# A change to a kernel

A Trainium2 kernel in raw Bass. Each change is traced through the code before it is run; then its result is given, and at the end why.

## The inputs

From the reference program:

~~~python
D_MODEL = 1024
BATCH = 1
SEQ = 512
DEPTH = 1
GRID_W = 64
CTX_LEN = 256
RMS_EPS = 1e-6
D_MIX = 2 * D_MODEL
HEAD_DIM = 64
SSD_WIDTH = D_MIX // 2
SSD_HEADS = SSD_WIDTH // HEAD_DIM
SSD_GROUPS = 4
SSD_HPG = SSD_HEADS // SSD_GROUPS
SSD_STATE = 128
SSD_CONV = 5
SSD_CHUNK = 128
SSD_CONV_DIM = SSD_WIDTH + 2 * SSD_GROUPS * SSD_STATE
HY_WIDTH = D_MIX - SSD_WIDTH
HY_HEADS = HY_WIDTH // HEAD_DIM
HY_ORDER = 2
HY_SHORT = 3
HY_EMB = 33
HY_BANDS = (HY_EMB - 1) // 2
HY_HIDDEN = 64
HY_TARGET = 1e-2
HY_FAST_DECAY = 0.3
HY_SLOW_DECAY = 1.5
HY_MAX_DECAY = math.log(HY_TARGET) / HY_FAST_DECAY
HY_MIN_DECAY = math.log(HY_TARGET) / HY_SLOW_DECAY
PEER_HEADS = 8
PEER_KEYS = 128
PEER_EXPERTS = PEER_KEYS * PEER_KEYS
PEER_TOPK = 16
PEER_DKEY = 256
PEER_BLOCK = 128
OFF_XBC = SSD_WIDTH
OFF_DT = OFF_XBC + SSD_CONV_DIM
OFF_HY = OFF_DT + 2 * SSD_HEADS
D_IN_PROJ = OFF_HY + (HY_ORDER + 1) * HY_WIDTH
DEPTH_2 = 2
N_EVEN = (DEPTH_2 + 1) // 2
N_ODD = DEPTH_2 // 2
def setup_inputs(seed=0):
    out = dict(first_inputs(seed))
    for name, value in second_inputs(seed + 1).items():
        if name != "x":
            out[name + "_2"] = value
    return out
def setup_inputs(seed=0):
    import zlib
    import numpy as np
    out = dict(_drawn_inputs(seed))
    spreads = {}
    factors = {'ssd_d': 2.803}
    for name, (base, spread) in spreads.items():
        noise = np.random.default_rng([zlib.crc32(name.encode()), seed]).standard_normal(out[name].shape)
        drawn = base * np.exp(spread * noise) if base else spread * noise
        out[name] = jnp.asarray(drawn.astype(out[name].dtype))
    for name, factor in factors.items():
        out[name] = (out[name] * factor).astype(out[name].dtype)
    return out
~~~

## The kernel

This version passes the check below. Parts that the changes do not touch are left out, as marked.

~~~python
import concourse.bass as bass
from concourse import mybir
from contextlib import ExitStack
import numpy as np
F32 = mybir.dt.float32
F32R = mybir.dt.float32r
U32 = mybir.dt.uint32
ALU = mybir.AluOpType
ACT = mybir.ActivationFunctionType
AX = mybir.AxisListType
NEG = -3.0e38
ALPHA = 4.0 ** 0.25
class Signals:
    def __init__(self, nc, ctx):
        self.nc, self.ctx = nc, ctx
        self.sems, self.place, self.n, self.dry = {}, {}, {}, True
    def sem(self, who):
        if who not in self.sems:
            self.sems[who] = self.ctx.enter_context(self.nc.semaphore("s_" + who))
        return self.sems[who]
    def on(self, who, *key):
        self.n[who] = self.n.get(who, 0) + 1
        self.mark(who, *key)
        return self.sem(who), 1
    def dma(self, who, *key):
        self.n[who] = self.n.get(who, 0) + 16
        self.mark(who, *key)
        return self.sem(who), 16
    def mark(self, who, *key):
        if key:
            now = (who, self.n.get(who, 0))
            assert (self.dry and self.place.get(key, now) == now) or self.place[key] == now, key
            self.place[key] = now
    def at(self, *key):
        if self.dry and key not in self.place:
            return None, 0
        who, n = self.place[key]
        return self.sem(who), n
    def last(self, who):
        return self.sem(who), self.n.get(who, 0)
# ... lines 41 to 43 left out
    def instruction(self, *args, **kw):
        return self
# ... lines 46 to 52 stand in the diff
    ("sinf", 2), ("hy_fb", 16), ("hy_norm", 8), ("norm2", 8), ("final_norm", 8), ("ln_g", 48), ("ln_b", 48),
    ("rg_cw", 16), ("rg_cb", 4), ("rg_ba", 4), ("rg_bx", 4), ("rg_lam", 4), ("ml_cw", 32), ("ml_cb", 8),
# ... lines 55 to 60 left out
    at, out = 0, {}
# ... lines 62 to 68 left out
def stream_order():
    out = [("w_mod", 0, 16), ("w_in", 0, 16), ("w_mod", 16, 32), ("w_in", 16, 32), ("w_out", 0, 16), ("wq", 0, 16),
           ("pu", 0, 128), ("pv", 0, 128)]
    out += [("f1i0", 0, 44), ("f1o0", 0, 22), ("ev", 0, 8), ("ev", 16, 8), *(("ev", 8 + i // 2 + 4 * (i % 2), 1) for i in range(8)), ("evo", 0, 8), ("f2i0", 0, 44), ("f2o0", 0, 22)]
    out += [("f1i1", 0, 44), ("f1o1", 0, 22), ("od", 0, 25), ("pause", 0, 3), ("odo", 0, 8), ("f2i1", 0, 44), ("f2o1", 0, 22)]
    return out
class Program:
    def __init__(self, nc, T, ctx):
        self.nc, self.T = nc, T
        self.S = Signals(nc, ctx)
        self.size = 53100
        self.at0 = (nc.sbuf_base + 63) // 64 * 64
        self.A = nc.alloc_sbuf_tensor_at("A", [128, self.size], F32, offset=self.at0)
        self.rounded = {}
        self.PS = [ctx.enter_context(nc.psum_tensor(f"ps{i}", [128, 512], F32)) for i in range(8)]
        self.top = 0
        self.st0 = self.al(1024 * RS)
        self.wr0 = self.al(2048 * RW)
        self.prm0 = self.al(NPRM)
        self.cst0 = self.al(NCST)
# ... lines 89 to 94 left out
        self.units = [(n, i + j) for n, i, m in stream_order() for j in range(m)]
        wq = max(u for u, x in enumerate(self.units) if x[0] == "wq")
        self.rest = self.units.index(("pause", 0))
        self.lo_of = ["g" if wq + RW < u <= wq + RW + UT or u == 16 else "v" for u in range(len(self.units))]
# ... lines 99 to 102 left out
        self.bank_of, self.before = {}, {}
# ... lines 104 to 109 left out
    def al(self, n):
        at = self.top
        self.top += (n + 7) // 8 * 8
        assert self.top <= self.size, (self.top, self.size)
        return at
    def v(self, at, n):
        return self.A[:, at:at + n]
    def vr(self, at, n):
        if (at, n) not in self.rounded:
            self.rounded[at, n] = self.nc.alloc_sbuf_tensor_at(f"r{len(self.rounded)}", [128, n], F32R, offset=self.at0 + 4 * at)
        return self.rounded[at, n][:, :]
    def prm(self, name, k=0, n=1):
        return self.v(self.prm0 + PRM[name][0] + k, n)
    def cst(self, name, k=0, n=None):
        at, m = CST[name]
        return self.v(self.cst0 + at + k, m if n is None else n)
    def H(self, k):
        return self.v(self.HX + 512 * k, 512)
# ... lines 128 to 131 left out
    def pair(self, at, nt, w=512):
# ... lines 133 to 145 left out
    def end(self, who, stage):
        self.S.mark(who, who, "end", stage)
    def after(self, e, who, stage):
        for o in "tvag":
            if o != who:
                e.wait_ge(*self.S.at(o, "end", stage))
    def take(self, who, K):
        c = self.cur[who]
        self.cur[who] = c + K
        return range(c // 8, (c + K) // 8)
    def load(self, s, u):
# ... lines 157 to 172 stand in the diff
    def weights_s(self, s, K):
        for u in self.take("s", K):
            self.load(s, u + RS)
    def weights_a(self, a, K):
        for u in self.take("a", K):
            self.hi(a, u + RW)
    def weights_v(self, v, K):
        for u in self.take("v", K):
            self.lo(v, "v", u + RW)
    def weights_g(self, g, K):
        for u in self.take("g", K):
            self.lo(g, "g", u + RW)
    def group(self, t, outs, rhss, K, *key, need=None, k0=0, first=True, final=True):
        S = self.S
        for k in range(k0, K):
            u, j = divmod(self.cur["t"], 8)
            self.cur["t"] += 1
            at = self.wr0 + 2048 * (u % RW)
            hi, lo = (self.vr(at + a, 1024)[:, 128 * j:128 * j + 128] for a in (0, 1024))
            if j == 0:
                t.wait_ge(*S.at("lo", u))
# ... lines 194 to 208 left out
    def part_hi(self, a, src, at, n, *key):
        a.activation(self.vr(at, n), src, ACT.Copy).then_inc(*self.S.on("a", *key))
    def part_lo(self, e, who, src, at, lo, n, *key):
        e.tensor_tensor(self.vr(lo, n), src, self.vr(at, n).bitcast(F32), ALU.subtract).then_inc(*self.S.on(who, *key))
    def rms_a(self, a, srcs, n, wk, tag, need):
        S = self.S
        for k, s in enumerate(srcs):
# ... lines 216 to 219 left out
            a.activation(self.v(wk + 512 * (k % 2), n), s, ACT.Square).then_inc(*S.on("a", "sq", tag, k))
    def rms_t(self, t, nt, n, wk, tag, b, mat="ones"):
        S = self.S
        for k in range(nt):
            t.wait_ge(*S.at("sq", tag, k))
            t.matmul(self.PS[b][:, 0:n], self.cst(mat), self.v(wk + 512 * (k % 2), n), start=k == 0, stop=k == nt - 1).then_inc(*S.on("t", "sqsum", tag, k))
    def rstd_v(self, v, nt, n, scale, eps, out, tag, b):
        S = self.S
# ... lines 228 to 230 left out
        S = self.S
# ... lines 232 to 234 left out
        S = self.S
        v.wait_ge(*S.at("root", tag))
        v.reciprocal(out, out).then_inc(*S.on("v", "rstd", tag))
    def apply_v(self, v, srcs, dsts, n, gains, r, tag, parts, shifted=True):
        S, nt = self.S, len(srcs)
# ... lines 240 to 247 left out
        S, nt = self.S, len(dsts)
# ... lines 249 to 251 left out
    def apply_a(self, a, dsts, n, shifts, tag, parts):
        S = self.S
        for k in range(len(dsts)):
            a.wait_ge(*S.at("scaled", tag, k))
            if shifts is not None:
                a.activation(dsts[k], dsts[k], ACT.Identity, bias=shifts[k], scale=1.0).then_inc(*S.on("a", "shifted", tag, k))
# ... lines 258 to 262 left out
    def norm_sums_g(self, g, tag, res, wk, mean):
        S = self.S
        q, d = self.v(wk, 512), self.v(wk + 1536, 512)
        if mean:
            g.wait_ge(*S.at(*res[1]))
            g.tensor_tensor(d, self.H(0), self.H(1), ALU.add).then_inc(*S.on("g"))
            for k in (2, 3):
                g.wait_ge(*S.at(*res[k]))
                g.wait_ge(*S.last("g"))
                g.tensor_tensor(d, d, self.H(k), ALU.add).then_inc(*S.on("g", "four", tag, k))
        for k in range(1, 7):
            if mean and k == 5:
                g.wait_ge(*S.at("four mean", tag))
                g.wait_ge(*S.at(*res[5]))
                g.tensor_tensor(d, self.H(4), self.H(5), ALU.add).then_inc(*S.on("g"))
            if mean and k == 6:
                g.wait_ge(*S.at(*res[6]))
                g.wait_ge(*S.last("g"))
                g.tensor_tensor(d, d, self.H(6), ALU.add).then_inc(*S.on("g", "sum", tag))
            g.wait_ge(*S.at("sq", tag, k))
            if k > 1:
                g.wait_ge(*S.at("sq sum", tag, k - 1))
            g.tensor_tensor(q, q, self.v(wk + 512 * (1 + k % 2), 512), ALU.add).then_inc(*S.on("g", "sq sum", tag, k))
    def norm_square_a(self, a, tag, k, need, wk):
        S = self.S
        a.wait_ge(*S.at(*need))
        if k >= 3:
            a.wait_ge(*S.at("sq sum", tag, k - 2))
# ... lines 291 to 294 left out
        S = self.S
# ... lines 296 to 298 left out
        S = self.S
# ... lines 300 to 306 left out
        S = self.S
# ... lines 308 to 314 left out
        S = self.S
# ... lines 316 to 330 left out
        S = self.S
# ... lines 332 to 335 left out
    def norm_apply_v(self, v, tag, last, dsts, gains, eps, banks, mean, parts):
        S = self.S
# ... lines 338 to 341 left out
        if mean:
# ... lines 343 to 348 left out
            v.wait_ge(*S.at("sq column", tag))
            v.wait_ge(*S.last("v"))
            v.scalar_tensor_tensor(out=var, in0=qcol[:, 0:4], scalar=1.0 / 1024, in1=nm, op0=ALU.mult, op1=ALU.add).then_inc(*S.on("v", "var", tag))
        else:
            v.wait_ge(*S.at("sq column", tag))
# ... lines 354 to 361 left out
        for k in range(8):
            if mean:
                v.wait_ge(*S.at("centred", tag, k))
            v.scalar_tensor_tensor(out=dsts[k], in0=self.H(k), scalar=gains[k], in1=self.PS[banks[2]][:, :], op0=ALU.mult, op1=ALU.mult).then_inc(*S.on("v", "scaled", tag, k))
# ... lines 366 to 370 left out
    def norm_apply_a(self, a, tag, dsts, shifts, parts):
        S = self.S
        for k in range(8):
# ... lines 374 to 377 left out
            if parts is not None:
                a.activation(self.vr(parts + 512 * k, 512), dsts[k], ACT.Identity, bias=shifts[k], scale=1.0).then_inc(*S.on("a"))
                a.wait_ge(*S.last("a"))
            a.activation(dsts[k], dsts[k], ACT.Identity, bias=shifts[k], scale=1.0).then_inc(*S.on("a", "whole", tag, k))
    def norm_parts_g(self, g, tag, dsts, parts):
        S = self.S
# ... lines 384 to 386 left out
    def group_pair(self, t, outs, rhs, keys, need):
        S = self.S
        u0 = self.cur["t"] // 8
        self.cur["t"] += 16
        for k in range(8):
            t.wait_ge(*S.at(*need[k]))
            for i in range(2):
                at = self.wr0 + 2048 * ((u0 + i) % RW)
                hi, lo = (self.vr(at + x, 1024)[:, 128 * k:128 * k + 128] for x in (0, 1024))
                if k == 0:
                    t.wait_ge(*S.at("lo", u0 + i))
# ... lines 398 to 405 left out
    def part_t(self, t, u, out, rhs, ks, *key, need=None, start=0, stop=7):
        S = self.S
        t.wait_ge(*S.at("lo", u))
        at = self.wr0 + 2048 * (u % RW)
        for k in ks:
            hi, lo = (self.vr(at + x, 1024)[:, 128 * (k % 8):128 * (k % 8) + 128] for x in (0, 1024))
# ... lines 412 to 421 left out
        S = self.S
# ... lines 423 to 425 left out
    def softplus_v(self, v, x, e, w, p, tag, parts=(0, 1, 2)):
        S = self.S
        on, last = S.on, S.last
# ... lines 429 to 450 left out
    def lay_first(self):
        self.top = self.base
        L = self.L1 = Area()
        L.CHX = self.al(4096)
        L.mark = self.top
        L.CHB, L.CHC = self.al(3072), self.al(2048)
        L.XTOK, L.BTOK, L.XDF, L.HS = self.al(6144), self.al(3072), self.al(4096), self.al(8192)
        L.WKB = self.al(2048)
        L.DT, L.AA, L.AC, L.DTE, L.ET, L.DW, L.S1, L.S2, L.S3 = (self.al(192) for _ in range(9))
        L.WDT = self.al(256)
        L.SCM, L.ROW, L.AL = self.al(16), self.al(1024), self.al(32)
        L.XN, L.XC, L.WK, L.SQ = L.HS, L.CHB, self.HX, L.HS
# ... lines 463 to 477 stand in the diff
                S.mark("t", "used", u)
        if k == 7:
# ... lines 480 to 503 stand in the diff
                               op0=ALU.add, op1=ALU.mult).then_inc(*S.on("v", "modcol", i))
    def pre_s(self, s):
        s.dma_start(self.v(self.prm0, NPRM), self.T["prm"]).then_inc(*self.S.dma("prm", "prm"))
        for u in range(RS):
            self.load(s, u)
        for n in range(4):
            self.weights_s(s, 32)
    def pre_t(self, t):
        S, L = self.S, self.L1
        t.wait_ge(*S.at("silu c"))
# ... lines 514 to 520 stand in the diff
                t.matmul(self.PS[0][:, :], self.cst("ones"), self.v(L.SQ, 512), start=True, stop=True).then_inc(*S.on("t", "sqsum", "x", 0))
                t.wait_ge(*S.at("squares", "ctx"))
                t.matmul(self.PS[1][:, 0:256], self.cst("ones"), self.v(L.SQ + 4096, 256), start=True, stop=True).then_inc(*S.on("t", "sqsum", "ctx", 0))
                for i in range(2):
# ... lines 525 to 531 stand in the diff
        self.end("t", "pre")
    def pre_a(self, a):
        S, L, T = self.S, self.L1, self.T
        a.dma_start(self.v(self.HX, 4096).rearrange("p (k t) -> p k t", k=8), T["xT"].rearrange("(k p) t -> p k t", p=128)).then_inc(*S.dma("x", "x"))
# ... lines 536 to 553 stand in the diff
            x = self.v(L.CHX + 512 * k, 512)
            a.wait_ge(*S.at("scaled", "x", k))
            a.activation(self.vr(L.XN + 512 * k, 512), x, ACT.Identity, bias=self.mod(0, k), scale=1.0).then_inc(*S.on("a"))
            a.wait_ge(*S.last("a"))
            a.activation(x, x, ACT.Identity, bias=self.mod(0, k), scale=1.0).then_inc(*S.on("a", "shifted", "x", k))
        for k in range(8):
            x, shift = self.v(L.BTOK + 256 * k, 256), self.v(self.MOD + 48 + k, 1)
            a.wait_ge(*S.at("scaled", "ctx", k))
            a.activation(self.vr(L.WKB + 256 * k, 256), x, ACT.Identity, bias=shift, scale=1.0).then_inc(*S.on("a"))
            a.wait_ge(*S.last("a"))
            a.activation(x, x, ACT.Identity, bias=shift, scale=1.0).then_inc(*S.on("a", "shifted", "ctx", k))
# ... lines 565 to 589 stand in the diff
            for i, at in ((0, 8), (1, 56)):
                v.scalar_tensor_tensor(out=self.v(self.COL + 8 * i + 4 * h, 4), in0=self.v(self.MOD + at + 4 * h, 4), scalar=1.0, in1=self.prm("norm1", 4 * h, 4),
                                       op0=ALU.add, op1=ALU.mult).then_inc(*S.on("v", "modcol half", i, h))
            v.wait_ge(*S.last("v"))
# ... lines 594 to 604 stand in the diff
            if k in (4, 6, 8):
                self.pre_lo_v(v, k - 2)
            if k == 5:
                self.weights_v(v, 8)
        for k in range(8):
            v.scalar_tensor_tensor(out=self.v(L.BTOK + 256 * k, 256), in0=self.v(L.XC + 256 * k, 256), scalar=self.col(1, k), in1=r2, op0=ALU.mult, op1=ALU.mult).then_inc(*S.on("v", "scaled", "ctx", k))
        self.end("v", "pre")
    def scaled_v(self, v, k, r1):
        S, L = self.S, self.L1
        v.scalar_tensor_tensor(out=self.v(L.CHX + 512 * k, 512), in0=self.H(k), scalar=self.col(0, k), in1=r1, op0=ALU.mult, op1=ALU.mult).then_inc(*S.on("v", "scaled", "x", k))
    def pre_lo_v(self, v, k):
        S, L = self.S, self.L1
        v.wait_ge(*S.at("shifted", "x", k))
        self.part_lo(v, "v", self.v(L.CHX + 512 * k, 512), L.XN + 512 * k, L.XN + 4096 + 512 * k, 512, "nlo", "x", k)
    def pre_g(self, g):
        S, L, T = self.S, self.L1, self.T
        g.dma_start(self.v(self.cst0, NCST), T["cst"]).then_inc(*S.dma("cst", "cst"))
        g.dma_start(self.v(L.XC, 2048).rearrange("p (k t) -> p k t", k=8), T["ctxT"].rearrange("(k p) t -> p k t", p=128)).then_inc(*S.dma("ctx", "ctx"))
        g.dma_start(self.v(L.WDT, 256), T["w_dt"]).then_inc(*S.dma("wdt", "wdt"))
        q = self.v(L.SQ + 4096, 256)
        for k in range(1, 8):
            g.wait_ge(*S.at("ctx sq", k))
            if k > 1:
                g.wait_ge(*S.last("g"))
            g.tensor_tensor(q, q, self.v(L.SQ + 4096 + 256 * k, 256), ALU.add).then_inc(*S.on("g"))
# ... lines 630 to 635 left out
        for k in range(8):
            g.wait_ge(*S.at("shifted", "ctx", k))
# ... lines 638 to 640 left out
        S, L = self.S, self.L1
# ... lines 642 to 645 left out
    def conv_t(self, t):
        S, L, PS = self.S, self.L1, self.PS
        u0 = self.cur["t"] // 8
        self.cur["t"] += 16
        xn, ctx = self.pair(L.XN, 8), lambda k: (self.vr(L.WKB + 256 * k, 256), self.vr(L.XDF + 2048 + 256 * k, 256))
        for rhs, name, b, n in ((xn, "x", 0, 512), (ctx, "ctx", 2, 256)):
            for k in range(8):
                t.wait_ge(*S.at("nlo", name, k))
                for i in range(2):
                    at = self.wr0 + 2048 * ((u0 + i) % RW)
                    hi, lo = (self.vr(at + x, 1024)[:, 128 * k:128 * k + 128] for x in (0, 1024))
                    if k == 0:
                        t.wait_ge(*S.at("lo", u0 + i))
                    xh, xl = rhs(k)
                    t.matmul(PS[b + i][:, 0:n], hi, xh, start=k == 0, stop=False)
                    t.matmul(PS[b + i][:, 0:n], hi, xl, start=False, stop=False)
                    m = t.matmul(PS[b + i][:, 0:n], lo, xh, start=False, stop=k == 7)
                    if k == 7 and b == 2:
                        m.then_inc(*S.on("t", "used", u0 + i))
# ... lines 665 to 671 stand in the diff
        m.then_inc(*S.on("t", "dt"))
        self.totok_t(t, 0)
        for o in range(2, 16):
            outs, rhss = [PS[o % 2][:, 0:512]], [xn]
            if o < 12:
                outs, rhss = outs + [PS[2 + o % 2][:, 0:256]], rhss + [ctx]
# ... lines 678 to 692 left out
        L = self.L1
# ... lines 694 to 699 left out
        S = self.S
# ... lines 701 to 713 left out
        S, L = self.S, self.L1
        b, b2 = 4 + 2 * (o % 2), 5 + 2 * (o % 2)
        dst, w, at = (L.XTOK, 1024, 128 * o) if o < 8 else (L.BTOK, 512, 128 * (o - 8))
# ... lines 717 to 720 left out
    def conv_v(self, v):
        S, L, PS = self.S, self.L1, self.PS
# ... lines 723 to 730 left out
        for o in range(16):
            self.weights_v(v, 8)
            if o == 14:
# ... lines 734 to 737 left out
                v.tensor_tensor(self.v(L.DTE, 192), PS[5][:, 0:192], self.v(L.AC, 192), ALU.subtract).then_inc(*S.on("v", "to end"))
# ... lines 739 to 744 left out
            v.tensor_scalar(self.v(ab, n), self.v(pb, n), self.prm("ssd_cw", o), self.prm("ssd_cb", o), ALU.mult, ALU.add).then_inc(*S.on("v"))
# ... lines 746 to 752 left out
            if o == 1:
                v.wait_ge(*S.at("dt"))
                v.tensor_tensor(d3, PS[7][:, 0:192].rearrange("p (c h) -> p c h", c=6), row6(self.prm("dt_bias", 0, 32)), ALU.add).then_inc(*S.on("v", "dt biased"))
# ... lines 756 to 763 left out
    def conv_a(self, a):
        S, L, PS = self.S, self.L1, self.PS
# ... lines 766 to 768 left out
        for o in range(16):
# ... lines 770 to 775 left out
            a.activation(self.v(pb + 2, 512), PS[o % 2][:, 0:512], ACT.Copy).then_inc(*S.on("a"))
            if o < 12:
                a.activation(self.v(pb + 518, 256), PS[2 + o % 2][:, 0:256], ACT.Copy).then_inc(*S.on("a"))
# ... lines 779 to 806 left out
    def states_g(self, g):
        S, L = self.S, self.L1
# ... lines 809 to 812 left out
        for n, (d, c) in enumerate(self.WALK):
            if n >= 2:
                g.wait_ge(*S.at("state mm", n - 2))
            g.tensor_tensor(self.v(L.WKB + 1024 * (n % 2), 1024).rearrange("p (h q) -> p h q", h=16),
                            self.v(L.XTOK + 1024 * c, 1024).rearrange("p (h q) -> p h q", h=16),
                            self.v(L.DW + 32 * c + 16 * d, 16).unsqueeze(2).to_broadcast([128, 16, 64]), ALU.mult).then_inc(*S.on("g", "xw", n))
        self.end("g", "states")
        for c in (2, 1):
            x = self.v(L.XTOK + 1024 * c, 1024).rearrange("p (h q) -> p h q", h=16)
            g.wait_ge(*S.at("xdf", c))
            g.tensor_tensor(x, x, self.v(L.DT + 32 * c + 16, 16).unsqueeze(2).to_broadcast([128, 16, 64]), ALU.mult).then_inc(*S.on("g", "xd", c))
    def states_t(self, t):
        S, L = self.S, self.L1
        t.wait_ge(*S.at("conv in", 15))
        for n, (d, c) in enumerate(self.WALK):
# ... lines 828 to 834 left out
            for g in range(3 * n, 3 * n + 3) if n < 8 else ():
                if g == 16:
                    t.wait_ge(*S.at("modrow", 4))
                self.modmm_t(t, 4 + g // 8, 6 + g // 8 % 2, range(g % 8, g % 8 + 1))
            if n in (5, 7):
                self.modtr_t(t, (n + 3) // 2, 4 + (n + 3) // 2 % 2)
        self.end("t", "states")
# ... lines 842 to 849 stand in the diff
            for q in range(2):
                o, ps = self.v(dst + 512 * q, 512), self.PS[2 * (n % 2) + q][:, :]
# ... lines 852 to 856 left out
                e = self.v(L.ET + 32 * c + 16 * d + 8 * q, 8).unsqueeze(2).to_broadcast([128, 8, 64])
# ... lines 858 to 862 left out
            S.mark("v", "state", n)
            if n in (3, 6, 8):
# ... lines 865 to 870 stand in the diff
        for h in range(16):
            a.activation(self.v(dst + 1024 * c + 64 * h, 64), self.v(L.XTOK + 1024 * c + 64 * h, 64), ACT.Copy, scale=self.v(L.DT + 32 * c + 16 * d + h, 1)).then_inc(*self.S.on("a"))
        self.S.mark("a", key, c)
# ... lines 874 to 887 stand in the diff
            self.weights_s(s, 32)
    def prod_s(self, s):
        S, L = self.S, self.L1
# ... lines 891 to 901 left out
    def prod_t(self, t):
        S, L, PS = self.S, self.L1, self.PS
        for o in range(8):
            g = o // 2
            if o < 5 and o != 1:
                t.wait_ge(*S.at("modrow", 6 + o))
                self.modmm_t(t, 7 + o, 6)
            if o < 6:
                if o:
                    t.wait_ge(*S.at("modset", 5 + o))
                self.modtr_t(t, 6 + o, 7)
            if o % 2 == 0:
                if g:
                    t.wait_ge(*S.at("cbm", g - 1))
                else:
                    t.wait_ge(*S.at("state", 9))
                    t.wait_ge(*S.at("modset", 5))
# ... lines 919 to 921 left out
            for h in (2 * o, 2 * o + 1):
                for d in range(2):
                    n = 2 * h + d
                    if n == 3:
                        t.wait_ge(*S.at("modrow", 7))
                        self.modmm_t(t, 8, 6)
# ... lines 928 to 930 left out
                    for c in range(4):
                        m = t.matmul(PS[3 + n % 3][:, 128 * c:128 * c + 128], self.v(L.AA + 32 * c + 16 * d + h, 1).to_broadcast([128, 128]),
                                     self.cst(("triF", "triB")[d]), start=True, stop=True)
                    m.then_inc(*S.on("t", "sums", n))
# ... lines 935 to 940 stand in the diff
        if hh == 0 and o >= 2:
# ... lines 942 to 956 left out
    def prod_a(self, a):
        S, L, PS = self.S, self.L1, self.PS
# ... lines 959 to 966 stand in the diff
                if n >= 4:
                    a.wait_ge(*S.at("products", n // 2 - 2))
# ... lines 969 to 974 stand in the diff
            if k == 6:
                a.wait_ge(*S.at("queries", 31))
            self.part_hi(a, self.v(L.XR[k], 512), L.XN2 + 512 * k, 512, "xn hi", k)
    def prod_v(self, v):
        S, L, PS = self.S, self.L1, self.PS
# ... lines 980 to 987 stand in the diff
            if o % 2 == 0:
                v.wait_ge(*S.at("cb", g))
# ... lines 990 to 992 left out
                for d in range(2):
                    cb = self.v(L.WKB + 1024 * (g % 2) + 512 * d, 512).rearrange("p (c t) -> p c t", c=4)
                    v.tensor_tensor(cb, PS[2][:, :].rearrange("p (c t) -> p c t", c=4),
                                    self.cst(("triF", "triB")[d]).unsqueeze(1).to_broadcast([128, 4, 128]), ALU.mult).then_inc(*S.on("v", "cbm d", g, d))
                S.mark("v", "cbm", g)
            for h in (2 * o, 2 * o + 1):
                for d in range(2):
# ... lines 1000 to 1004 left out
                    for c in range(4):
# ... lines 1006 to 1011 stand in the diff
                if h and h % 2 == 0:
# ... lines 1013 to 1023 left out
    def y_v(self, v, o):
        S, L = self.S, self.L1
        y = self.v(L.CHX + 512 * o, 512)
        v.wait_ge(*S.at("products", 2 * o + 1))
        v.scalar_tensor_tensor(out=y, in0=y, scalar=self.prm("ssd_d", o), in1=self.PS[o % 2][:, :], op0=ALU.mult, op1=ALU.add).then_inc(*S.on("v", "y", o))
    def prod_g(self, g):
        S, L = self.S, self.L1
# ... lines 1031 to 1047 left out
        S, L = self.S, self.L1
        for o in range(8):
            self.weights_s(s, 8)
    def gate_lo(self, e, who, k):
        S, L = self.S, self.L1
        e.wait_ge(*S.at("xn hi", k))
# ... lines 1054 to 1059 left out
        S, L, PS = self.S, self.L1, self.PS
# ... lines 1061 to 1076 left out
        S, L, PS = self.S, self.L1, self.PS
# ... lines 1078 to 1097 left out
        S, L = self.S, self.L1
# ... lines 1099 to 1114 left out
    def gate_scale_v(self, v, q):
        S, L = self.S, self.L1
        v.wait_ge(*S.at("rstd", ("ssd", q)))
        for i in (2 * q, 2 * q + 1):
            y = self.v(L.CHX + 512 * i, 512)
            v.scalar_tensor_tensor(out=y, in0=y, scalar=self.prm("ssd_norm", i), in1=self.gate_r(q), op0=ALU.mult, op1=ALU.mult).then_inc(*S.on("v"))
# ... lines 1121 to 1126 left out
        L = self.L2 = Area()
        L.OS, L.HF, L.YF = self.L1.CHX, self.L1.mark, self.L1.mark + 4096
        L.VC, L.UT = self.al(4096), self.al(4096)
        L.WK, L.XP = self.al(1028), self.al(2048)
        L.TB, L.KW, L.M, L.H2 = self.al(8192), self.al(2048), self.al(1536), self.al(512)
        L.DEC, L.W3 = self.HX, self.HX + 2048
        L.ZP, L.W12 = L.KW, L.KW + 1536
        L.h, L.kk = self.A[0:64, L.KW + 1024:L.KW + 1536], self.A[0:64, L.KW + 512:L.KW + 1024]
        L.hs = [self.A[0:64, L.H2:L.H2 + 512], self.A[0:64, L.W3 + 1536:L.W3 + 2048]]
        L.a, L.b, L.sm = (self.A[0:64, L.W3 + 512 * i:L.W3 + 512 * i + 512] for i in range(3))
        L.KWS, L.SQ = (L.OS, L.KW), L.OS + 2048
        L.ST = self.al(64)
# ... lines 1139 to 1144 left out
        L.norm = (0, 1, 2, 3)
        L.parts = [(L.HF + 512 * k, L.TB + 512 * k) for k in range(8)]
# ... lines 1147 to 1153 left out
        S, L = self.S, self.L2
# ... lines 1155 to 1158 left out
        S, L = self.S, self.L2
# ... lines 1160 to 1174 left out
        S, L = self.S, self.L2
# ... lines 1176 to 1178 left out
        S, L, T = self.S, self.L2, self.T
# ... lines 1180 to 1185 left out
        S, L, PS = self.S, self.L2, self.PS
# ... lines 1187 to 1199 left out
        S, L = self.S, self.L2
# ... lines 1201 to 1211 left out
        S, L = self.S, self.L2
# ... lines 1213 to 1216 left out
        S, L = self.S, self.L2
# ... lines 1218 to 1252 left out
        S, L, T = self.S, self.L2, self.T
# ... lines 1254 to 1268 left out
        S, L, T = self.S, self.L2, self.T
# ... lines 1270 to 1279 left out
        S, L = self.S, self.L2
# ... lines 1281 to 1287 left out
        S, L = self.S, self.L2
# ... lines 1289 to 1297 left out
        ps = self.bank_t(t, "fil", r, 8)
        t.matmul(ps[0:1, :], self.A[0:64, hh:hh + 1], L.a, start=True, stop=True).then_inc(*S.on("t", "fil", r, 8))
    def sums_v(self, v, r):
        S, L = self.S, self.L2
# ... lines 1302 to 1306 left out
        S, L = self.S, self.L2
# ... lines 1308 to 1323 left out
        S, L = self.S, self.L2
# ... lines 1325 to 1341 left out
        S, L = self.S, self.L2
# ... lines 1343 to 1350 left out
        S, L = self.S, self.L2
# ... lines 1352 to 1376 left out
        S, L = self.S, self.L2
# ... lines 1378 to 1388 left out
        S, L = self.S, self.L2
# ... lines 1390 to 1399 left out
        S, L = self.S, self.L2
# ... lines 1401 to 1413 left out
        S, L = self.S, self.L2
# ... lines 1415 to 1432 left out
        S, L = self.S, self.L2
# ... lines 1434 to 1441 left out
        S, L = self.S, self.L2
        ps = self.bank_t(t, "ut", o)
# ... lines 1444 to 1448 left out
        S, L = self.S, self.L2
# ... lines 1450 to 1454 left out
        S, L = self.S, self.L2
# ... lines 1456 to 1460 left out
        S, L = self.S, self.L2
# ... lines 1462 to 1468 left out
        S, L = self.S, self.L2
        ps = self.bank_t(t, "spread", o)
# ... lines 1471 to 1477 left out
        S, L = self.S, self.L2
# ... lines 1479 to 1481 left out
        S, L = self.S, self.L2
# ... lines 1483 to 1486 left out
        S, L = self.S, self.L2
# ... lines 1488 to 1492 left out
        S, L = self.S, self.L2
# ... lines 1494 to 1501 left out
        S, L = self.S, self.L2
# ... lines 1503 to 1507 left out
        S, L, T = self.S, self.L2, self.T
# ... lines 1509 to 1520 left out
        ps = self.bank_t(t, "wo", o) if ks[0] == 0 else self.ps("wo", o)
# ... lines 1522 to 1524 left out
        return tuple(self.vr(at, 512) for at in self.L2.parts[k])
    def long_t(self, t):
        S, L = self.S, self.L2
# ... lines 1528 to 1575 left out
        S, L = self.S, self.L2
# ... lines 1577 to 1615 left out
        S, L = self.S, self.L2
# ... lines 1617 to 1656 left out
        S, L = self.S, self.L2
# ... lines 1658 to 1672 left out
        L = self.L3 = Area()
        L.HN = self.HR
        self.top = L.HN + 8192
        L.XT, L.ROWS, L.ACC = self.al(1024), self.al(6144), self.al(1024)
        L.DOT, L.COEF, L.GATE, L.IDX = (self.al(128) for _ in range(4))
        L.SP = self.al(4 * NT)
        shared = self.top
        L.ET = self.al(3 * NT)
        mark = self.top
        L.QT, L.SK, L.SC0, L.S2 = self.al(8192), self.al(256), self.al(4096), self.al(1024)
        L.V16, L.IF, L.I16 = self.al(1024), self.al(1024), self.al(128)
        L.SV, L.EG, L.GG = (self.al(256) for _ in range(3))
# ... lines 1685 to 1865 left out
    def topk_v(self, v):
# ... lines 1867 to 1888 left out
        for tt in range(4):
            v.wait_ge(*last("v"))
            v4 = self.v(L.V16 + 256 * tt, 256).rearrange("p (h s k) -> p h s k", h=8, s=2)
            c4 = self.v(L.CA, 2048).rearrange("p (h a b) -> p h a b", h=8, a=16)
# ... lines 1893 to 2065 left out
    def prepare_a(self, a, c):
        S = self.S
        if 0 <= c < 128:
            ac, hi, lo = self.act_parts(c)
# ... lines 2070 to 2073 left out
    def prepare_g(self, g, c):
        S = self.S
        if 0 <= c < 128:
            ac, hi, lo = self.act_parts(c)
# ... lines 2078 to 2517 left out
    def even_a(self, a):
# ... lines 2519 to 2531 left out
        for n in range(8):
            a.wait_ge(*S.at("rg", n))
            a.activation(self.v((L.R, L.I)[n // 4] + 512 * (n % 4), 512), self.ps("rg", n)[:, :], ACT.Sigmoid,
                         bias=self.prm(("rg_ba", "rg_bx")[n // 4], n % 4), scale=1.0).then_inc(*on("a", "out", "rg", n))
# ... lines 2536 to 3629 left out
def blocks(w):
    K, N = w.shape
    a = w.reshape(K // 128, 128, N // 128, 128).transpose(2, 0, 1, 3)
    return units(a.reshape(-1, 128, 128))
def units(a):
# ... lines 3635 to 3668 left out
def lay_out(I):
# ... lines 3670 to 3673 left out
    P = {
# ... lines 3675 to 3690 left out
    prm = np.concatenate([P[n] for n, _ in PRM_COLS], 1)
# ... lines 3692 to 3739 left out
~~~

## The check

Each version is built for the chip and then run in the instruction-level simulator with its race detector on. The run must end, and the outputs must be finite and agree with the reference within bounds. A version can fail by a data race, a semaphore race, a deadlock, NaN or inf, wrong values, a read of memory that it has not written, or a refusal by the build. The simulator fills memory that was never written with NaN and refuses most reads of bytes that still belong to an earlier tile.

## Change 1, to the kernel above

~~~diff
--- before.py
+++ after.py
@@ -46,7 +46,6 @@
 class Area:
     pass
 RS, RW = 3, 3
-RAW = ("w_mod",)
 PRM_COLS = [
     ("c", 8), ("cctx", 8), ("b_mod", 48), ("norm1", 8), ("ssd_cw", 80), ("ssd_cb", 16), ("a_log", 32),
     ("dt_bias", 32), ("ssd_d", 8), ("ssd_norm", 8), ("hy_sw", 72), ("hy_sb", 24), ("hy_b1", 1), ("hy_b2", 1),
@@ -157,16 +156,19 @@
         if u < len(self.units) and self.units[u][0] != "pause":
             name, i = self.units[u]
             if u >= RS and self.units[u - RS][0] != "pause":
-                s.wait_ge(*self.S.at("used" if self.units[u - RS][0] in RAW else "lo", u - RS))
+                s.wait_ge(*self.S.at("used" if self.raw(u - RS) else "lo", u - RS))
             s.dma_start(self.v(self.st0 + 1024 * (u % RS), 1024), self.T[name][i]).then_inc(*self.S.dma(f"st{u % RS}", "load", u))
+    def raw(self, u):
+        name, i = self.units[u]
+        return name == "w_mod" and 16 <= i < 28
     def hi(self, a, u):
-        if u < len(self.units) and self.units[u][0] not in RAW + ("pause",):
+        if u < len(self.units) and self.units[u][0] != "pause" and not self.raw(u):
             a.wait_ge(*self.S.at("load", u))
             if u >= RW and self.units[u - RW][0] != "pause":
                 a.wait_ge(*self.S.at("used", u - RW))
             a.activation(self.vr(self.wr0 + 2048 * (u % RW), 1024), self.v(self.st0 + 1024 * (u % RS), 1024), ACT.Copy).then_inc(*self.S.on("a", "hi", u))
     def lo(self, e, who, u):
-        if u < len(self.units) and self.units[u][0] not in RAW + ("pause",) and self.lo_of[u] == who:
+        if u < len(self.units) and self.units[u][0] != "pause" and not self.raw(u) and self.lo_of[u] == who:
             at = self.wr0 + 2048 * (u % RW)
             e.wait_ge(*self.S.at("hi", u))
             e.tensor_tensor(self.vr(at + 1024, 1024), self.v(self.st0 + 1024 * (u % RS), 1024), self.vr(at, 1024).bitcast(F32), ALU.subtract).then_inc(*self.S.on(who, "lo", u))
@@ -463,15 +465,26 @@
         self.top = L.mark
         L.XN2 = self.al(8192)
         self.top = L.AL + 32
+        L.SC4 = self.al(32)
         L.XR = [L.BTOK + 512 * k for k in range(6)] + [self.al(512), L.ROW]
+    def modrows(self, n):
+        return 2 if 4 <= n < 7 else 4
     def modmm_t(self, t, n, b, ks=range(8)):
         S, L = self.S, self.L1
         for k in ks:
             u, j = divmod(self.cur["t"], 8)
             self.cur["t"] += 4
-            if j == 0:
-                t.wait_ge(*S.at("load", u))
-            m = t.matmul(self.PS[b][0:2, :], self.v(L.SCM + 2 * k, 2), self.v(self.st0 + 1024 * (u % RS) + 128 * j, 512), start=k == 0, stop=k == 7)
+            if self.raw(u):
+                if j == 0:
+                    t.wait_ge(*S.at("load", u))
+                m = t.matmul(self.PS[b][0:2, :], self.v(L.SCM + 2 * k, 2), self.v(self.st0 + 1024 * (u % RS) + 128 * j, 512), start=k == 0, stop=k == 7)
+            else:
+                if j == 0:
+                    t.wait_ge(*S.at("lo", u))
+                    t.wait_ge(*S.at("c parts"))
+                at = self.wr0 + 2048 * (u % RW) + 128 * j
+                t.matmul(self.PS[b][0:4, :], self.vr(L.SC4, 32)[:, 4 * k:4 * k + 4], self.vr(at, 512), start=k == 0, stop=False)
+                m = t.matmul(self.PS[b][0:4, :], self.vr(L.SC4, 32)[:, 4 * k:4 * k + 4], self.vr(at + 1024, 512), start=False, stop=k == 7)
             if j == 4 or k == ks[-1]:
                 m.then_inc(*S.on("t"))
             if j == 4:
@@ -480,24 +493,33 @@
             S.mark("t", "modmm", n)
     def modtr_t(self, t, n, b):
         S, L = self.S, self.L1
+        R = self.modrows(n)
         t.wait_ge(*S.at("modrow", n))
         for o in range(4):
             at = L.ROW + 512 * (n % 2) + 128 * o
-            m = t.transpose(self.PS[b][:, 2 * o:2 * o + 2], self.A[0:2, at:at + 128], self.A[0:2, self.cst0:self.cst0 + 2])
+            m = t.transpose(self.PS[b][:, R * o:R * o + R], self.A[0:R, at:at + 128], self.A[0:R, self.cst0:self.cst0 + R])
         m.then_inc(*S.on("t", "modtr", n))
     def modrow_v(self, v, n, b):
         S, L = self.S, self.L1
+        R = self.modrows(n)
         v.wait_ge(*S.at("modmm", n))
         if n >= 2:
             v.wait_ge(*S.at("modtr", n - 2))
         at = L.ROW + 512 * (n % 2)
-        v.tensor_copy(self.A[0:2, at:at + 512], self.PS[b][0:2, :]).then_inc(*S.on("v", "modrow", n))
+        v.tensor_copy(self.A[0:R, at:at + 512], self.PS[b][0:R, :]).then_inc(*S.on("v", "modrow", n))
     def modset_v(self, v, n, b):
         S = self.S
+        R = self.modrows(n)
         v.wait_ge(*S.at("modtr", n))
         m3 = self.v(self.MOD, 96).rearrange("p (a o) -> p o a", a=2)[:, 4 * n:4 * n + 4, :]
-        v.tensor_tensor(m3, self.PS[b][:, 0:8].rearrange("p (o a) -> p o a", a=2),
-                        self.prm("b_mod", 4 * n, 4).unsqueeze(2).to_broadcast([128, 4, 2]), ALU.add).then_inc(*S.on("v", "modset", n))
+        ps = self.PS[b][:, 0:4 * R].rearrange("p (o a) -> p o a", a=R)
+        bias = self.prm("b_mod", 4 * n, 4).unsqueeze(2).to_broadcast([128, 4, 2])
+        if R == 2:
+            v.tensor_tensor(m3, ps, bias, ALU.add).then_inc(*S.on("v", "modset", n))
+        else:
+            v.tensor_tensor(m3, ps[:, :, 2:4], bias, ALU.add).then_inc(*S.on("v"))
+            v.wait_ge(*S.last("v"))
+            v.tensor_tensor(m3, m3, ps[:, :, 0:2], ALU.add).then_inc(*S.on("v", "modset", n))
     def modcol_v(self, v, i, at, name):
         S = self.S
         v.scalar_tensor_tensor(out=self.v(self.COL + 8 * i, 8), in0=self.v(self.MOD + at, 8), scalar=1.0, in1=self.prm(name, 0, 8),
@@ -514,7 +536,7 @@
         for n in range(4):
             if n >= 2:
                 t.wait_ge(*S.at("modrow", n - 2))
-            self.modmm_t(t, n, 2 + n % 2, range(6) if n == 3 else range(8))
+            self.modmm_t(t, n, 2 + n % 2, range(4) if n == 3 else range(8))
             if n == 2:
                 t.wait_ge(*S.at("cst"))
                 t.wait_ge(*S.at("squares", "x"))
@@ -525,7 +547,7 @@
                     self.modtr_t(t, i, 4 + i)
         t.wait_ge(*S.at("modset", 0))
         self.modtr_t(t, 2, 4)
-        self.modmm_t(t, 3, 3, range(6, 8))
+        self.modmm_t(t, 3, 3, range(4, 8))
         t.wait_ge(*S.at("modset", 1))
         self.modtr_t(t, 3, 5)
         self.warm_t(t, 6, 2)
@@ -536,18 +558,24 @@
         a.wait_ge(*S.at("prm"))
         pc = self.prm("c", 0, 16).rearrange("p (a k) -> p k a", a=2)
         a.activation(self.v(L.SCM, 16).rearrange("p (k a) -> p k a", a=2), pc, ACT.Silu).then_inc(*S.on("a", "silu c"))
+        c4 = self.vr(L.SC4, 32).rearrange("p (k r) -> p k r", r=4)
+        a.wait_ge(*S.last("a"))
+        a.activation(c4[:, :, 0:2], self.v(L.SCM, 16).rearrange("p (k a) -> p k a", a=2), ACT.Copy).then_inc(*S.on("a", "c upper"))
         a.activation(self.v(L.AL, 32), self.prm("a_log", 0, 32), ACT.Exp).then_inc(*S.on("a", "a exp"))
-        a.wait_ge(*S.at("x"))
-        for k in range(8):
-            a.activation(self.v(L.SQ + 512 * k, 512), self.H(k), ACT.Square).then_inc(*S.on("a", "x sq", k))
-        a.wait_ge(*S.at("ctx"))
-        for k in range(8):
-            a.activation(self.v(L.SQ + 4096 + 256 * k, 256), self.v(L.XC + 256 * k, 256), ACT.Square).then_inc(*S.on("a", "ctx sq", k))
+        for u in range(RW):
+            self.hi(a, u)
+        for c in range(13):
+            self.weights_a(a, 8)
+            if c == 4:
+                a.wait_ge(*S.at("x"))
+            for k in range(2 * c - 8, 2 * c - 6) if 4 <= c < 8 else ():
+                a.activation(self.v(L.SQ + 512 * k, 512), self.H(k), ACT.Square).then_inc(*S.on("a", "x sq", k))
+            if c == 8:
+                a.wait_ge(*S.at("ctx"))
+            for k in range(4 * c - 32, 4 * c - 28) if 8 <= c < 10 else ():
+                a.activation(self.v(L.SQ + 4096 + 256 * k, 256), self.v(L.XC + 256 * k, 256), ACT.Square).then_inc(*S.on("a", "ctx sq", k))
         self.rstd_a(a, self.v(L.XTOK + 1024, 512), "x")
         self.rstd_a(a, self.v(L.XTOK + 2560, 256), "ctx")
-        for n in range(3):
-            self.weights_a(a, 32)
-        self.weights_a(a, 8)
         for k in range(8):
             if k in (1, 3):
                 self.weights_a(a, 16 if k == 1 else 8)
@@ -565,25 +593,35 @@
         self.end("a", "pre")
     def pre_v(self, v):
         S, L = self.S, self.L1
+        c4 = self.vr(L.SC4, 32).rearrange("p (k r) -> p k r", r=4)
+        v.wait_ge(*S.at("c upper"))
+        v.tensor_tensor(c4[:, :, 2:4], self.v(L.SCM, 16).rearrange("p (k a) -> p k a", a=2), c4[:, :, 0:2].bitcast(F32), ALU.subtract).then_inc(*S.on("v", "c parts"))
+        for u in range(RW):
+            self.lo(v, "v", u)
         q = self.v(L.SQ, 512)
-        for k in range(1, 8):
-            v.wait_ge(*S.at("x sq", k))
-            if k > 1:
-                v.wait_ge(*S.last("v"))
-            v.tensor_tensor(q, q, self.v(L.SQ + 512 * k, 512), ALU.add).then_inc(*S.on("v"))
-        S.mark("v", "squares", "x")
         r1, r2 = self.v(L.XTOK + 1024, 512), self.v(L.XTOK + 2560, 256)
-        for n in range(2):
-            self.modrow_v(v, n, 2 + n)
+        for c in range(12):
+            self.weights_v(v, 8)
+            if c in (3, 7):
+                self.modrow_v(v, c // 4, 2 + c // 4)
+            for k in range(max(2 * c - 8, 1), 2 * c - 6) if 4 <= c < 8 else ():
+                v.wait_ge(*S.at("x sq", k))
+                if k > 1:
+                    v.wait_ge(*S.last("v"))
+                v.tensor_tensor(q, q, self.v(L.SQ + 512 * k, 512), ALU.add).then_inc(*S.on("v"))
+            if c == 7:
+                S.mark("v", "squares", "x")
         self.rstd_v(v, 1, 512, 1.0 / 1024, 1e-6, r1, "x", 0)
         self.rstd_v(v, 1, 256, 1.0 / 1024, 1e-6, r2, "ctx", 1)
         for n in range(2):
             self.modset_v(v, n, 4 + n)
+        self.modrow_v(v, 2, 2)
+        self.weights_v(v, 8)
         self.rstd_v2(v, r1, "x")
         xn = [self.v(L.CHX + 512 * k, 512) for k in range(8)]
         for h in range(2):
-            self.modrow_v(v, 2 + h, 2 + h)
             if h:
+                self.modrow_v(v, 3, 3)
                 self.scaled_v(v, 2, r1)
             self.modset_v(v, 2 + h, 4 + h)
             v.wait_ge(*S.last("v"))
@@ -594,11 +632,9 @@
             if h == 0:
                 for k in range(2):
                     self.scaled_v(v, k, r1)
-        for n in range(3):
-            self.weights_v(v, 32)
         self.pre_lo_v(v, 0)
         self.rstd_v2(v, r2, "ctx")
-        self.weights_v(v, 24)
+        self.weights_v(v, 16)
         for k in range(3, 9):
             if k < 8:
                 self.scaled_v(v, k, r1)
@@ -665,7 +701,7 @@
                         S.mark("t", "proj", i)
             t.wait_ge(*S.at("wdt"))
             t.wait_ge(*S.at("shifted", name, 7))
-            for tt in range(4) if b == 0 else (4, 5):
+            for tt in (0, 1) if b == 0 else (2, 3, 4, 5):
                 for k in range(8):
                     x = self.v(L.CHX + 512 * k + 128 * tt, 128) if tt < 4 else self.v(L.BTOK + 256 * k + 128 * (tt - 4), 128)
                     m = t.matmul(PS[7][:, 32 * tt:32 * tt + 32], x, self.v(L.WDT + 32 * k, 32), start=k == 0, stop=k == 7)
@@ -842,8 +878,7 @@
     def states_v(self, v):
         S, L = self.S, self.L1
         self.after(v, "v", "conv")
-        for n in range(3):
-            self.weights_v(v, 32)
+        self.weights_v(v, 72)
         for n, (d, c) in enumerate(self.WALK):
             dst = self.state_after(d, c)
             before = None if n % 5 == 0 else self.state_after(*self.WALK[n - 1])
@@ -865,6 +900,7 @@
                 self.modrow_v(v, {3: 4, 6: 5, 8: 6}[n], {3: 6, 6: 7, 8: 6}[n])
             if n in (7, 9):
                 self.modset_v(v, (n + 1) // 2, 4 + (n + 1) // 2 % 2)
+        self.weights_v(v, 24)
         self.end("v", "states")
     def scaled_tokens_a(self, a, dst, c, d, key):
         L = self.L1
@@ -874,14 +910,14 @@
     def states_a(self, a):
         S, L = self.S, self.L1
         self.after(a, "a", "conv")
-        for n in range(3):
-            self.weights_a(a, 32)
+        self.weights_a(a, 72)
         for c in (0, 3, 2, 1):
             self.scaled_tokens_a(a, L.XDF, c, 0, "xdf")
         for c, n in ((0, 2), (3, 7)):
             a.wait_ge(*S.at("xw", n))
             a.wait_ge(*S.last("a"))
             self.scaled_tokens_a(a, L.XTOK, c, 1, "xd")
+        self.weights_a(a, 24)
         self.end("a", "states")
     def states_s(self, s):
         for n in range(3):
@@ -935,6 +971,8 @@
                 if h:
                     self.products_t(t, h - 1)
         self.products_t(t, 15)
+    def row_ahead(self, n):
+        return 2 <= n < 6 or (8 <= n < 20 and n % 4 < 3)
     def products_t(self, t, h):
         S, L, PS = self.S, self.L1, self.PS
         o, hh = h // 2, h % 2
@@ -959,8 +997,8 @@
         self.after(a, "a", "states")
         a.activation(self.stat(4)[:, 0:1], self.cst("one1"), ACT.Exp).then_inc(*S.on("a"))
         for o in range(8):
-            if o < 5:
-                self.weights_a(a, 32)
+            if o < 5 and o != 1:
+                self.weights_a(a, 8 if o else 32)
             for n in range(4 * o, 4 * o + 4):
                 ea, dm = self.v(L.WK + 512 * (n % 4), 512), self.v(L.WK + 2048 + 512 * (n % 4), 512)
                 a.wait_ge(*S.at("sums", n))
@@ -969,6 +1007,8 @@
                 a.activation(ea, PS[3 + n % 3][:, :], ACT.Exp).then_inc(*S.on("a", "decay", n))
                 a.wait_ge(*S.at("decay min", n))
                 a.activation(dm, dm, ACT.Exp).then_inc(*S.on("a", "decay exp", n))
+                if self.row_ahead(n):
+                    self.weights_a(a, 8)
         a.wait_ge(*S.at("cb", 3))
         for k in range(8):
             a.wait_ge(*S.at("xn back", k))
@@ -980,8 +1020,9 @@
         self.after(v, "v", "states")
         for o in range(8):
             g = o // 2
+            if o < 5 and o != 1:
+                self.weights_v(v, 8 if o else 32)
             if o < 5:
-                self.weights_v(v, 32)
                 self.modrow_v(v, 7 + o, 6)
             if o < 6:
                 self.modset_v(v, 6 + o, 7)
@@ -1006,6 +1047,8 @@
                         v.tensor_scalar(self.v(dm + 128 * c, 128), PS[3 + n % 3][:, 128 * c:128 * c + 128], self.v(L.AC + 32 * c + 16 * d + h, 1), 0.0,
                                         ALU.subtract, ALU.min).then_inc(*S.on("v"))
                     S.mark("v", "decay min", n)
+                    if self.row_ahead(n):
+                        self.weights_v(v, 8)
                     if d:
                         v.wait_ge(*S.at("decay exp", n))
                         v.tensor_tensor(self.v(dm, 512), self.v(dm, 512), self.v(L.WKB + 1024 * (g % 2) + 512, 512), ALU.mult).then_inc(*S.on("v", "weights", n))
~~~

### Trace

1. Hunks in order.
- `RAW` goes. `raw(u)` names w_mod pieces 16..27. `load`, `hi` and `lo` follow it (st and wr slots u%3).
- `L.SC4` takes 32 words at `L.AL + 32`. `modrows` gives 2 or 4. `modmm_t` gains an f32r form writing `PS[b][0:4]`; `modtr_t`, `modrow_v` and `modset_v` take R rows.
- `pre_t` splits n=3 at k=4. `pre_a` and `pre_v` interleave weight splitting with squares; `modrow_v(2)` moves.
- `conv_t` moves tt 2,3 behind the ctx projection.
- `states_v/a` split 96 into 72 + 24.
- `prod_a/v` spread their units with `row_ahead`.

2. Unit numbers: `stream_order` entries are (name, start, count). w_mod 0..15 are units 0..15, w_in 0..15 are 16..31, w_mod 16..47 are 32..63, and w_in continues at 64. Raw units are therefore 32..43. Each `modmm_t` n takes 8×4/8 = 4 units: n=4,5,6 use 32..43 and n=7..11 use 44..63. `modrows` returns 2 for exactly n=4..6, so the shapes agree with `raw`.

3. SC4 writes: ScalarE fills columns 0:2 after `a.wait_ge(*S.last("a"))` on the SCM write. VectorE waits "c upper" and fills 2:4 through the same `vr(L.SC4, 32)`. TensorE waits "c parts", the later write. All 32 words have writers. `XR[6]` is allocated after SC4, so those two do not overlap. Later layouts over this address are partly left out.

4. Arithmetic: rows 0:2 of the output are c_hi·(w_hi+w_lo), and rows 2:4 are c_lo·(w_hi+w_lo). `start` is true only on the first hi matmul of k=0; the lo matmul stops at k=7. After transposition column 4o+r holds row r. `modset_v` adds `ps[:, :, 2:4]` to bias, waits on itself, and adds `ps[:, :, 0:2]`. Each add has one PSUM input, as the Trainium skill's PSUM page requires. "modset" is marked on the second add. The identity grows to 4×4 at `cst0`; its table is left out, but a 2×2 corner already served as identity.

5. Operand legality: `self.vr(at, 512)` is a new view of words written under `vr(..., 1024)`. The addresses agree: j=0 or 4 gives offsets 0 or 512 in the 1024-word half. `hi` and `lo` write every one of them before "lo" u. The output [4,512] fits one 2 KiB bank.

6. Slot reuse: could load u overwrite a staged unit still being read? Non-raw slots wait "lo" u−3, whose instruction waited "hi", so both readers have finished. Load 35 waits "used" 32, load 47 waits "lo" 44. For wr, `hi` 44 waits "used" 41, later on TensorE than the use of unit 29, which last filled slot 2.

7. Startup counts: ScalarE does 0..2, then c=0..12 gives 3..15, then 16,17 and 18. VectorE does 0..2, then 3..14, then 15, then 16,17 and 18: 96+8+16+8 = 128, the same as before. Unit 16 belongs to GpSimd, so VectorE skips it.

8. Can startup deadlock? VectorE c=3 does `lo` 6 then row 0; `hi` 6 needs "used" 3, which TensorE reaches freely. c=7 does `lo` 10 (needs "used" 7), then row 1. x squares are made at ScalarE c=4..7 and consumed at VectorE c=4..7, k=1 at c=4 and k=6,7 at c=7. ctx squares end at c=9. TensorE, after unit 11, waits for squares and rows, all available by then. `hi` 15 at c=12 needs "used" 12, which TensorE issues in `range(4)` after row 1. VectorE then does row 2 and `lo` 15 before `rstd_v2`; the ScalarE root comes after `hi` 15. Units 14,15 run after `modtr_t(2)`, which needs "modset" 0 and row 2, both earlier on VectorE. No cycle.

9. Conv: dt for tt 2,3 reads `CHX + 512k + 128tt` after "shifted" x 7, still satisfied. All six column groups of `PS[7]` are filled before "dt". Question: does anything overwrite CHX once "proj" 0,1 is marked? The mark falls at `k == 7` of the ctx pass, now before the tt 2,3 reads; formerly all x reads preceded it. `y_v` later reads CHX as an accumulated stream, so the convolution probably stores there. The store for o=0 is needed by `totok_t(t, 0)`, which follows "dt" on TensorE, so TensorE order does not hold that store back. VectorE's printed wait on "dt" is at o=1. The store and its waits lie in left-out lines, so this place stays open: a possible race, not shown.

10. States: pre takes ScalarE to unit 18, and conv's 16 calls to 34. 72/8 = 9 units cover 35..43, all raw and skipped. The trailing 24 cover 44..46 and need "used" 41..43, issued by TensorE at n=7 at the latest. ScalarE's "xdf" and VectorE's state updates stand ahead of these waits. No cycle.

11. Prod counts: 4 at o=0; n=2..5 gives 4; o=2,3,4 give 1 each; n=8,9,10,12,13,14,16,17,18 give 9. Total 20, equal to 5×32/8: units 47..66.

12. Prod deadlock, first trip: `modmm_t(7)` uses 44..47; `hi` 47 needs "used" 44, and 48..50 need 45..47. TensorE does not depend on ScalarE decay there. At n=3 `modmm_t(8)` uses 48..51. `hi` 51 follows decay exp 2, which needs sums 2 (already issued) and "used" 48. VectorE's `lo` 51 comes after "decay min" 2, which is what ScalarE needs. It closes.

13. Middle and last: n=3,4,5 give 52,53,54, needing 49..51. At o=2 `modmm_t(9)` needs 55; ScalarE reaches it after n=7, whose sums 7 precede it on TensorE, and products 1 has been issued. At o=4 units 60..62 come from n=12..14 and 63 from the o=4 head, needing "used" 60. n=16..18 need 61..63, used before sums 16. The waits advance. The interleaving inside `prod_s` is left out, but its loads now wait on `lo`, which these steps supply.

14. Weighing: counts, slots, shapes and the wait graph hold. The new SC4 access is closed by "c parts". The riskiest access is the moved CHX read for tt 2,3, whose covering wait, if any, is not printed. The printed lines show no certain fault, so a pass is forecast, with a data race as the main alternative.

Verdict before the run: it passes the check (chance of passing: 63 in 100).

### Result

The version read memory that it had not written, or went out of bounds.

~~~text
RuntimeError: Attempt to read data for sbuf tensor r1_51 (id: 8) accessed memory that's potentially conflicting with
  - r49_99 (line 118, 
~~~

## Trying a fix

The message, cut after its first entry, says that a read through r1 meets memory conflicting with r49. `vr` numbers views by first use. If TensorE's code is generated first, and no left-out line there makes a view, `modmm_t` makes SC4 r0 and `self.vr(at, 512)` at `wr0` r1. Units 0..2 use r1..r12, the two rhs passes of `conv_t` r13..r48, and unit 18 makes r49: the 1024-word view at `wr0`. `hi` writes unit 0 through r49; TensorE reads it through r1. Same bytes, different tensor: the simulator refuses it. Step 5 judged this legal. The new f32r lines set it off, in both halves and for both j. A repair can read slices of the 1024-word views, as `group` does; changing the writers for every unit would break those readers.

~~~diff
--- before.py
+++ after.py
@@ -483,7 +483,8 @@
                     t.wait_ge(*S.at("lo", u))
                     t.wait_ge(*S.at("c parts"))
-                at = self.wr0 + 2048 * (u % RW) + 128 * j
-                t.matmul(self.PS[b][0:4, :], self.vr(L.SC4, 32)[:, 4 * k:4 * k + 4], self.vr(at, 512), start=k == 0, stop=False)
-                m = t.matmul(self.PS[b][0:4, :], self.vr(L.SC4, 32)[:, 4 * k:4 * k + 4], self.vr(at + 1024, 512), start=False, stop=k == 7)
+                at = self.wr0 + 2048 * (u % RW)
+                hi, lo = (self.vr(at + x, 1024)[:, 128 * j:128 * j + 512] for x in (0, 1024))
+                t.matmul(self.PS[b][0:4, :], self.vr(L.SC4, 32)[:, 4 * k:4 * k + 4], hi, start=k == 0, stop=False)
+                m = t.matmul(self.PS[b][0:4, :], self.vr(L.SC4, 32)[:, 4 * k:4 * k + 4], lo, start=False, stop=k == 7)
             if j == 4 or k == ks[-1]:
                 m.then_inc(*S.on("t"))
~~~

Both halves are now read through the tensors that `hi` and `lo` write, at the same addresses: j is 0 or 4, so each slice ends at word 512 or 1024. SC4 already has one view for all its users. No count, wait or space total moves. The main risk is a fault hidden so far: the dt reads of CHX for tt 2,3 now follow "proj", and a left-out convolution store may race with them. Chance of passing: 66 in 100.

The patched version passed the check.

The pass confirms that reading through slices of the 1024-word views removes the refusal. The r1 and r49 count is conditional on left-out lines; the pass does not prove it. Addresses, data, waits and order are unchanged, so the patch only quiets the check, giving up no overlap and no part of the change. The feared CHX race was not reported. The patched version was not run on a chip.

## Why change 1 failed

`vr` makes a tensor for every distinct `(at, n)`, through `alloc_sbuf_tensor_at`. The stated check refuses most reads of bytes that still belong to an earlier tile, so `modmm_t` here has to go through the name that the writer used. Before the change, w_mod pieces were read from their staging slot through the same tensor `A` that the DMA had written.

By the code, the operand's address and data are the same in the failing version and in the patched one, so only the checker objects; neither was run on a chip.

The trace in hindsight. Step 5 went wrong. It noticed that "`self.vr(at, 512)` is a new view of words written under `vr(..., 1024)`" and closed on equal addresses. The printed readers `group`, `group_pair`, `part_t` and `conv_t` all slice the 1024-word view, which was the pattern to compare with.

Step 14 carried the error on: "The printed lines show no certain fault" is false, since `vr` and the two lengths are printed, and the riskiest access was this alias and not the CHX read.

Step 3 holds for SC4: one name and one size for writers and reader.

Step 9's possible race over CHX is not borne out: the patched version leaves the moved tt 2,3 reads alone, and it passed. The waits that order them are still not printed. Step 6's count stands: units 29 and 44 are both 2 mod 3, and 32, 35, 38 and 41 between them are raw.

To carry over. When a change reads SBUF through a helper that allocates a tensor per (address, length), check that the reader uses the same pair as the writer and slices it, since most reads of equal bytes under another name are refused by this checker.
